# A change to a kernel

A Trainium2 kernel in Tile. Each change is traced through the code before it is run; then its result is given, and at the end why.

## The inputs

From the reference program:

~~~python
D_MODEL = 1024
BATCH = 1
SEQ = 256
DEPTH = 2
N_MIXERS = 2
N_A_LAYERS = (DEPTH + 1) // 2
N_B_LAYERS = DEPTH // 2
N_VRES = max(N_B_LAYERS - 1, 0)
D_FF = 2816
CHUNK = 128
D_SGU = 2 * D_MODEL
SGU_GROUPS = 16
SGU_GROUP_DIM = D_SGU // SGU_GROUPS
RWKV_HEAD = 64
RWKV_HEADS = D_MODEL // RWKV_HEAD
DECAY_LORA = 64
AAA_LORA = 64
MV_LORA = 32
GATE_LORA = 160
GN_EPS = 64e-5
LN_EPS = 1e-5
DN_ALPHA = (2 * DEPTH) ** 0.25
DN_BETA = (8 * DEPTH) ** -0.25
kernel_name = "hybrid_sgu_rwkv7_macaron_deepnorm"
_first_inputs = setup_inputs
_narrow_inputs = setup_inputs
~~~

The reference program's inputs, by name, type and shape:

~~~text
x: float32 [1, 256, 1024]
ln_g: float32 [2, 3, 1024]
ln_b: float32 [2, 3, 1024]
ffn_w_in: float32 [2, 2, 1024, 5632]
ffn_w_out: float32 [2, 2, 2816, 1024]
sgu_w_in: float32 [1, 1024, 4096]
sgu_b_in: float32 [1, 4096]
sgu_ln_g: float32 [1, 2048]
sgu_ln_b: float32 [1, 2048]
sgu_w_sp: float32 [1, 16, 128, 128]
sgu_b_sp: float32 [1, 16, 128]
sgu_w_out: float32 [1, 2048, 1024]
rwkv_mu: float32 [1, 6, 1024]
rwkv_w_rkv: float32 [1, 3, 1024, 1024]
rwkv_w0: float32 [1, 1024]
rwkv_w1: float32 [1, 1024, 64]
rwkv_w2: float32 [1, 64, 1024]
rwkv_a0: float32 [1, 1024]
rwkv_a1: float32 [1, 1024, 64]
rwkv_a2: float32 [1, 64, 1024]
rwkv_v0: float32 [0, 1024]
rwkv_v1: float32 [0, 1024, 32]
rwkv_v2: float32 [0, 32, 1024]
rwkv_g1: float32 [1, 1024, 160]
rwkv_g2: float32 [1, 160, 1024]
rwkv_k_k: float32 [1, 1024]
rwkv_k_a: float32 [1, 1024]
rwkv_r_k: float32 [1, 16, 64]
rwkv_gn_g: float32 [1, 1024]
rwkv_gn_b: float32 [1, 1024]
rwkv_w_o: float32 [1, 1024, 1024]
~~~

## The kernel

This version passes the check below. Parts that the changes do not touch are left out, as marked.

~~~python
import contextlib
import math
import numpy as np
import concourse.bacc as bacc
import concourse.bass as bass
import concourse.tile as tile
from concourse import mybir
from concourse.bass_utils import run_bass_kernel_spmd
F32 = mybir.dt.float32
F32R = mybir.dt.float32r
AF = mybir.ActivationFunctionType
ALU = mybir.AluOpType
AX = mybir.AxisListType
PSUM = bass.MemoryType.PSUM
DRAM = bass.MemoryType.DRAM
PE = mybir.EngineType.PE
SP = mybir.EngineType.SP
ENG = {PE, SP}
P = 128
D = 1024
DFF = 2816
NB = DFF // 256
DSGU = 2048
ALPHA = 4 ** 0.25
LN_EPS = 1e-5
GN_EPS = 64e-5
KAPPA = math.exp(-0.5)
NH = 16
LOAD_AHEAD = 8
SPLIT_AHEAD = 5
NOSYNC = mybir.DependencyInfo(mybir.DependencyClass.NoSync, mybir.DependencyReason.DATA)
ONCE = {"mu", "muT", "bsp", "bspT", "wc"}
N_RAW, N_W, N_WX, N_S4 = 4, 4, 6, 22
AHEAD = 4
def consts():
    i = np.arange(P)
    same = (i[:, None] // 64) == (i[None, :] // 64)
    tri = (same & (i[:, None] <= i[None, :])).astype(np.float32)
    s, t = (i % 64)[:, None], np.arange(64)[None, :]
    mask = np.concatenate([(s < t), (s <= t)], 1).astype(np.float32)
    return {
        "c_ident": np.eye(P, dtype=np.float32),
        "c_tri": tri, "c_mask": mask,
        "c_one": np.ones((1, D), np.float32),
        "c_eye32": np.eye(32, dtype=np.float32).reshape(1, 1024),
    }
class Stream:
    def __init__(self, tc, raw, wh, wl):
        self.tc, self.nc, self.raw, self.wh, self.wl = tc, tc.nc, raw, wh, wl
        self.units, self.loaded, self.done = [], [], []
        self.last, self.shut, self.native = {}, [], set()
        self.ext, self.turn, self.top = None, 0, -1
        self.ring = [None] * (N_W + N_WX)
    def add(self, parts):
        self.units.append(parts)
        return len(self.units) - 1
# ... lines 57 to 65 left out
    def load(self, now, upto=None):
        while len(self.loaded) < (upto or len(self.units)):
# ... lines 68 to 71 left out
            t = self.raw.tile([P, 1024], F32, tag="raw", name=f"raw{v}")
# ... lines 73 to 75 left out
    def advance(self, now, ahead, upto=None):
# ... lines 77 to 80 left out
        while len(self.done) < min(n, self.top + 1 + ahead, len(self.loaded)):
# ... lines 82 to 92 left out
            h = hp.tile([P, 1024], F32R, tag=f"wh{t}", name=f"wh{u}", bufs=1)
            l = lp.tile([P, 1024], F32R, tag=f"wl{t}", name=f"wl{u}", bufs=1)
# ... lines 95 to 100 left out
    def get(self, i):
        return self.done[i]
class Builder:
# ... lines 104 to 116 left out
    def extra(self, kind):
        if self.ext:
            self.ext.close()
        self.ext = contextlib.ExitStack()
        pool = self.ext.enter_context(self.tc.tile_pool(name="ext" + kind, bufs=1, reuse_waits="tile"))
        self.ws.ext = pool if kind == "w" else None
        self.xpool = pool if kind == "s" else None
    def op(self, fn, *keys):
        self.ops.append((fn, keys, self.ahead))
    def flush(self):
        if self.late:
            self.op(self.late)
        self.late = None
    def after(self, inst, other):
        self.tc.add_manual_dep(inst.ins, other.ins.name, NOSYNC, reason="slot")
    def w(self, key):
        return self.ws.get(self.uid[key])
    def run(self, first):
        for i, (_, keys, _) in enumerate(self.ops):
            for k in keys:
                if k not in self.uid:
                    self.uid[k] = self.ws.add(self.defs[k])
                    if k[0] in self.native:
                        self.ws.native.add(self.uid[k])
                self.ws.last[self.uid[k]] = i
        self.ws.load(-1, 2)
        first()
        for i, (fn, keys, ahead) in enumerate(self.ops):
            self.ws.advance(i - 1, ahead, max((self.uid[k] for k in keys), default=None))
            fn()
    def s4(self, name, dt=F32, x=False):
        self.n += 1
        if x:
            return self.xpool.tile([P, 1024], dt, tag="s4x", name=f"{name}_{self.n}", bufs=2 * N_WX)
        return self.sp.tile([P, 1024], dt, tag="s4", name=f"{name}_{self.n}")
    def small(self, name, shape, dt=F32, bufs=2):
        return self.sm.tile(shape, dt, tag=name, name=name, bufs=1 if name in ONCE or name[-1] in "01" else bufs)
    def bank(self, pool, tag, name):
        return pool.tile([P, 512], F32, tag=tag, name=name)
    def mmb(self):
        return self.bank(self.mmp, "mm", "mm")
    def tpb(self):
        return self.bank(self.tp, "tp", "tp")
    def accb(self):
        return self.bank(self.accp, "acc", "acc")
    def mm3(self, out, lh, ll, rh, rl, start, stop):
        mm = self.nc.tensor.matmul
        i = mm(out, lhsT=lh, rhs=rh, start=start, stop=False)
        mm(out, lhsT=lh, rhs=rl, start=False, stop=False)
        mm(out, lhsT=ll, rhs=rh, start=False, stop=stop)
        return i
    def split(self, h, l, src):
        self.nc.scalar.copy(h, src)
        self.nc.vector.tensor_tensor(l, src, h.bitcast(F32), op=ALU.subtract)
    def transpose8(self, src, evac, qs=(0, 1)):
        for q in qs:
            ps = self.tpb()
            for j in range(4):
                k = q * 4 + j
                self.nc.tensor.transpose(ps[:, j * P:(j + 1) * P], src[:, k * P:(k + 1) * P], self.ident)
            evac(q, ps)
    def to_cm(self, src):
        h, l = self.s4("xh", F32R), self.s4("xl", F32R)
        def evac(q, ps):
            s = slice(q * 512, q * 512 + 512)
            self.split(h[:, s], l[:, s], ps)
        self.transpose8(src, evac)
        return h, l
    def bcast(self, src, name):
        t = self.s4(name)
        self.nc.sync.dma_start(t, src.partition_broadcast(P))
        return t
    def load_gb(self, i, j):
        return self.bcast(self.a["ln_g"][i, j], "lng"), self.bcast(self.a["ln_b"][i, j], "lnb")
    def rsqrt(self, v, w):
        rs = self.small("rs", [P, w])
        self.nc.gpsimd.tensor_tensor(rs, v, self.mhalf[:, :w], op=ALU.pow)
        return rs
    def moments(self, st, eps):
        nc = self.nc
        mv = self.small("mv", [P, 2])
        nc.vector.bn_aggr(mv, st)
        ve = self.small("ve", [P, 1])
        nc.vector.tensor_scalar(ve, mv[:, 1:2], eps, None, op0=ALU.add)
        return mv, self.rsqrt(ve, 1)
    def affine(self, y, mv, rs, g, b, out):
        nc = self.nc
        nc.vector.scalar_tensor_tensor(y, y, mv[:, 0:1], g, op0=ALU.subtract, op1=ALU.mult)
        nc.vector.scalar_tensor_tensor(out, y, rs, b, op0=ALU.mult, op1=ALU.add)
    def layer_norm(self, acc, x, c, gb, store=None):
        nc = self.nc
        y = self.s4("y")
        st = self.small("st", [P, 2, 6])
        for n in range(2):
            s = slice(n * 512, n * 512 + 512)
            nc.vector.scalar_tensor_tensor(y[:, s], acc[n], c, x[:, s], op0=ALU.mult, op1=ALU.add)
            nc.vector.bn_stats(st[:, n, :], y[:, s])
        mv, rs = self.moments(st, LN_EPS / (ALPHA * ALPHA))
        xn = self.s4("x")
        for n in range(2):
            s = slice(n * 512, n * 512 + 512)
            self.affine(y[:, s], mv, rs, gb[0][:, s], gb[1][:, s], xn[:, s])
            if store is not None:
                nc.sync.dma_start(store[:, s], xn[:, s])
# ... lines 221 to 233 left out
    def def_cols(self, key, src, cols):
        v = src.rearrange("(k p) f -> p k f", p=P)
        w = 512 // len(cols)
        for u in range(4):
            parts = []
            for i, c in enumerate(cols):
                parts.append((
                    lambda t, i=i, w=w: t.rearrange("p (k g f) -> p k g f", k=2, f=w)[:, :, i, :],
                    v[:, 2 * u:2 * u + 2, c:c + w]))
            self.defs[key, u] = parts
    def keys(self, key):
        return [(key, u) for u in range(4)]
    def def_rows(self, key, src):
        self.defs[key] = [(lambda t: t, src)]
    def proj_both(self, key, xs, done, between=None):
        st = {}
        def go(m, us):
            def f():
                if m not in st:
                    st[m] = self.mmb()
                self.proj(st[m], m, xs()[m], key, us)
                if us[-1] == 3:
                    done(m, st[m])
            return f
# ... lines 258 to 262 left out
        st = {}
        def go(us):
            def f():
                if not st:
                    st[0] = self.mmb()
                self.proj(st[0], m, xs()[m], key, us)
                if us[-1] == 3:
                    done(m, st[0])
            return f
# ... lines 272 to 275 left out
    def ffn(self, i, j, S, hooks=(), store=None):
# ... lines 277 to 284 left out
        st = {"xs": [None, None], "h": {}, "hT": {}, "n": [0, 0]}
        def cm(m):
            def f():
                st["xs"][m] = self.to_cm(S["x"][m])
            return f
        def start():
            st["acc"] = [[self.accb() for n in range(2)] for m in range(2)]
        def done(c):
            def f(m, ps):
                if c not in st["h"]:
                    st["h"][c] = self.s4("h")
                hb = st["h"][c]
                o = m * 512
                nc.scalar.activation(hb[:, o + 256:o + 512], ps[:, 0:256], AF.Silu)
                nc.vector.tensor_tensor(hb[:, o:o + 256], hb[:, o + 256:o + 512], ps[:, 256:512], op=ALU.mult)
            return f
        def T(c):
            def f():
                ps = self.tpb()
                for m in range(2):
                    for k in range(2):
                        o = (k * 2 + m) * P
                        hh = m * 512 + k * P
                        nc.tensor.transpose(ps[:, o:o + P], st["h"][c][:, hh:hh + P], self.ident)
                t = self.s4("hT", F32R)
                self.split(t[:, 0:512], t[:, 512:1024], ps)
                st["hT"][c] = t
            return f
        def O(c, m, ns=(0, 1)):
            def f():
                t = st["hT"][c]
                us = [self.w((tag, "o", c, k)) for k in range(2)]
                for n in ns:
                    s = slice(n * 512, n * 512 + 512)
                    for k in range(2):
                        wh, wl = us[k]
                        o = (k * 2 + m) * P
                        self.mm3(st["acc"][m][n], t[:, o:o + P], t[:, 512 + o:512 + o + P], wh[:, s], wl[:, s],
                                 c == 0 and k == 0, c == NB - 1 and k == 1)
            self.op(f, *[(tag, "o", c, k) for k in range(2)])
        def ln(m):
            def f():
                S["x"][m] = self.layer_norm(st["acc"][m], S["x"][m], 0.5 / ALPHA, st["gb"], store and store[m])
            return f
        def gb():
            st["gb"] = self.load_gb(i, 2 * j)
        xs = lambda: st["xs"]
        if not self.late:
            self.ahead = 0
        self.op(start)
        self.op(cm(0))
        self.ahead = AHEAD
        self.flush()
        self.proj_seq((tag, "i", 0), 0, xs, done(0))
        self.proj_seq((tag, "i", 1), 0, xs, done(1), {1: [cm(1)]})
# ... lines 340 to 342 left out
        for c in range(2, NB):
            if c == 4:
                self.op(gb)
            if hooks and c in (NB - 5, NB - 3):
                self.op(hooks[c == NB - 3])
# ... lines 348 to 354 left out
        L = NB - 1
# ... lines 356 to 365 left out
    def sgu(self, S):
# ... lines 367 to 375 left out
        st = {"xs": [None, None], "p": {}, "pT": {}, "u": {}, "n": [0, 0], "bc": {}}
        def cm(m):
            def f():
                st["xs"][m] = self.to_cm(S["x"][m])
            return f
        def start():
            st["v"] = [[self.s4("vz") for h in range(2)] for m in range(2)]
            st["bv"] = [self.bcast(bin_[DSGU + h * D:DSGU + (h + 1) * D], "bv") for h in range(2)]
            st["vst"] = [self.small(f"vst{m}", [P, 4, 6]) for m in range(2)]
# ... lines 385 to 395 left out
        def start3():
            st["g"] = [self.bcast(a["sgu_ln_g"][0, h * D:(h + 1) * D], "slg") for h in range(2)]
            st["b"] = [self.bcast(a["sgu_ln_b"][0, h * D:(h + 1) * D], "slb") for h in range(2)]
        def start4():
            st["bu"] = [self.bcast(bin_[h * D:(h + 1) * D], "bu") for h in range(2)]
            st["acc"] = [[self.accb() for n in range(2)] for m in range(2)]
        def vdone(p):
            def f(m, ps):
                h, s = p // 2, slice((p % 2) * 512, (p % 2) * 512 + 512)
                v = st["v"][m][h][:, s]
                nc.vector.tensor_tensor(v, ps, st["bv"][h][:, s], op=ALU.add)
                nc.scalar.activation(v, v, AF.Gelu)
                nc.vector.bn_stats(st["vst"][m][:, p, :], v)
            return f
        def vln(m, h):
            def f():
                if h == 0:
                    st["vmom", m] = self.moments(st["vst"][m], LN_EPS)
                mv, rs = st["vmom", m]
                v = st["v"][m][h]
                self.affine(v, mv, rs, st["g"][h], st["b"][h], v)
            return f
        def wspT(h):
            def f():
                def evac(q, ps):
                    nc.scalar.copy(st["wT"][h][:, q * 512:q * 512 + 512], ps)
                self.transpose8(st["wsp"][h], evac)
            return f
        def bspT():
            ps = self.tpb()
            nc.tensor.transpose(ps[:, :16], st["bsn"], self.ident[:16, :16])
            st["bsp"] = self.small("bspT", [P, 16])
            nc.vector.tensor_copy(st["bsp"], ps[:, :16])
        def udone(p):
            def f(m, ps):
                if (p, 0) not in st["u"]:
                    t = self.s4("u")
                    for mm in range(2):
                        st["u"][p, mm] = t[:, mm * 512:mm * 512 + 512]
                u = st["u"][p, m]
                h, s = p // 2, slice((p % 2) * 512, (p % 2) * 512 + 512)
                nc.vector.tensor_tensor(u, ps, st["bu"][h][:, s], op=ALU.add)
                nc.scalar.activation(u, u, AF.Gelu)
            return f
        def M(p):
            def f():
                for m in range(2):
                    ps = self.tpb()
                    for i in range(4):
                        g = 4 * p + i
                        o = slice((g % 8) * P, (g % 8) * P + P)
                        nc.tensor.matmul(ps[:, i * P:i * P + P], lhsT=st["wT"][g // 8][:, o],
                                         rhs=st["v"][m][g // 8][:, o], start=True, stop=True)
                    for i in range(4):
                        g = 4 * p + i
                        s = slice(i * P, i * P + P)
                        u = st["u"][p, m][:, s]
                        nc.vector.scalar_tensor_tensor(u, ps[:, s], st["bsp"][:, g:g + 1], u,
                                                       op0=ALU.add, op1=ALU.mult)
            return f
        def T(p):
            def f():
                for m in range(2):
                    ps = self.tpb()
                    for i in range(4):
                        nc.tensor.transpose(ps[:, i * P:i * P + P], st["u"][p, m][:, i * P:i * P + P], self.ident)
                    t = self.s4("pT", F32R)
                    self.split(t[:, 0:512], t[:, 512:1024], ps)
                    st["pT"][p, m] = t
            return f
        def O(p, i, m):
            def f():
                t = st["pT"][p, m]
                n0 = st["n"][m]
                wh, wl = self.w(("so", 4 * p + i))
                for n in range(2):
                    s = slice(n * 512, n * 512 + 512)
                    self.mm3(st["acc"][m][n], t[:, i * P:i * P + P], t[:, 512 + i * P:512 + i * P + P],
                             wh[:, s], wl[:, s], n0 == 0, n0 == 15)
                st["n"][m] += 1
            self.op(f, ("so", 4 * p + i))
        def ln(m):
            def f():
                S["x"][m] = self.layer_norm(st["acc"][m], S["x"][m], 1.0 / ALPHA, st["gb"])
            return f
        def gb():
            st["gb"] = self.load_gb(0, 1)
        xs = lambda: st["xs"]
        self.op(start)
        self.op(cm(0))
        self.flush()
        self.proj_seq(("sv", 0), 0, xs, vdone(0))
        self.op(start2)
# ... lines 489 to 500 left out
        def group(p, m_, t_):
            for i in range(4):
                O(p, i, 0)
                O(p, i, 1)
                if i == 0:
                    self.op(m_)
                if i == 2:
                    self.op(t_)
        group(0, M(1), T(1))
        self.proj_both(("su", 3), xs, udone(3), {1: [M(2)], 3: [T(2)]})
        self.op(gb)
        self.ahead = 99
        group(1, M(3), T(3))
# ... lines 514 to 528 left out
    def rwkv(self, S):
        nc = self.nc
        a = {k[5:]: v for k, v in self.a.items() if k.startswith("rwkv_")}
        V, G, A = nc.vector, nc.gpsimd, nc.scalar
        mm = nc.tensor.matmul
        rw = lambda n, h, m: ("rw", n, h, m if {(n, 0), (n, 1)} & NATIVE else 0)
        for n in range(3):
            for h in range(2):
                for m in range(2):
                    self.def_cols(rw(n, h, m), a["w_rkv"][0, n], [h * 512])
                    if (n, m) in NATIVE:
                        self.native.add(rw(n, h, m))
        for k in range(8):
            self.def_rows(("rwo", k), a["w_o"][0, k * P:(k + 1) * P, :])
        st = {"xs": {}, "E": {}, "kk": [None, None], "kp": [None, None], "a": [None, None],
              "R": [None, None], "KB": [None] * 4, "KBT": {}, "A": {}, "VU": [None] * 4, "vb": [None, None],
              "sg": [None, None], "Y": {}, "o": {}, "xf": [None, None], "xx": [None, None]}
        def loads():
            mu = st["mu"] = self.small("mu", [48, P])
            nc.sync.dma_start(mu, a["mu"][0].rearrange("n (k p) -> (n k) p", p=P))
            w = st["w1a1"] = self.s4("w1a1")
            w4 = w.rearrange("p (k i e) -> p k i e", k=8, i=2)
            for i, n in enumerate(("w1", "a1")):
                nc.sync.dma_start(w4[:, :, i, :], a[n][0].rearrange("(k p) e -> p k e", p=P))
            for n, b0 in (("w2", "w0"), ("a2", "a0")):
                t = self.s4(n)
                nc.sync.dma_start(t[:64, :], a[n][0])
                nc.sync.dma_start(t[64:65, :], a[b0])
                st[n] = t
        def start():
            mu, w = st["mu"], st["w1a1"]
            w4 = w.rearrange("p (k i e) -> p k i e", k=8, i=2)
            ps = self.tpb()
            nc.tensor.transpose(ps[:, :48], mu, self.ident[:48, :48])
            muT = self.small("muT", [P, 48])
            V.tensor_copy(muT, ps[:, :48])
            wm = self.s4("w1a1m")
            wm4 = wm.rearrange("p (k i e) -> p k i e", k=8, i=2)
            for k in range(8):
                for i in range(2):
                    c = (3 + i) * 8 + k
                    A.activation(wm4[:, k, i, :], w4[:, k, i, :], AF.Copy, scale=muT[:, c:c + 1])
            st["mu"], st["w1a1"] = muT, (w, wm)
        def lora_g():
            st["g1"] = []
            for q in range(2):
                t = self.s4("g1")
                nc.sync.dma_start(t[:, :640].rearrange("p (k e) -> p k e", k=4),
                                  a["g1"][0, q * 512:q * 512 + 512, :].rearrange("(k p) e -> p k e", p=P))
                st["g1"].append(t)
        def lora_g2():
            t = self.s4("g2")
            nc.sync.dma_start(t, a["g2"][0, 0:P, :])
            t2 = self.s4("g2b")
            nc.sync.dma_start(t2[:32, :], a["g2"][0, P:160, :])
            st["g2"] = (t, t2)
        def params(*names):
            def f():
                for n in names:
                    src = a[n][0].rearrange("h j -> (h j)") if n == "r_k" else a[n][0]
                    st[n] = self.bcast(src, n)
            return f
        half = lambda q: slice(q * 512, q * 512 + 512)
        def cm(m, q):
            def f():
                if q == 0:
                    st["xf"][m], st["xx"][m] = self.s4("xf"), self.s4("xx")
                xf, xx = st["xf"][m], st["xx"][m]
                self.transpose8(S["x"][m], lambda q, ps: A.copy(xf[:, half(q)], ps), (q,))
                x3 = xf.rearrange("p (k t) -> p k t", k=8)
                d3 = xx.rearrange("p (k t) -> p k t", k=8)
                k = slice(q * 4, q * 4 + 4)
                V.tensor_tensor(d3[:, k, 1:P], x3[:, k, 0:P - 1], x3[:, k, 1:P], op=ALU.subtract)
                if m == 0:
                    V.tensor_scalar(d3[:, k, 0:1], x3[:, k, 0:1], -1.0, None, op0=ALU.mult)
                else:
                    p3 = st["xf"][0].rearrange("p (k t) -> p k t", k=8)
                    V.tensor_tensor(d3[:, k, 0:1], p3[:, k, P - 1:P], x3[:, k, 0:1], op=ALU.subtract)
            return f
        def mix(n, m, q, out):
            for k in range(4 * q, 4 * q + 4):
                s = slice(k * P, k * P + P)
                V.scalar_tensor_tensor(out[:, s], st["xx"][m][:, s], st["mu"][:, n * 8 + k:n * 8 + k + 1],
                                       st["xf"][m][:, s], op0=ALU.mult, op1=ALU.add)
        def mix_in(n, m, q):
            def f():
                if q == 0:
                    t = st["mix", n, m] = self.s4("mix", x=True)
                    if n > 2 or (n, m) in NATIVE:
                        st["xs"][n, m] = t
                    else:
                        st["xs"][n, m] = self.s4("mh", F32R, x=True), self.s4("ml", F32R, x=True)
                t, xs = st["mix", n, m], st["xs"][n, m]
                mix(n, m, q, t)
                if isinstance(xs, tuple):
                    self.split(xs[0][:, half(q)], xs[1][:, half(q)], t[:, half(q)])
            return f
        def lora1(m):
            def f():
                ps = self.tpb()
                for i, x in enumerate((st["xf"][m], st["xx"][m])):
                    for k in range(8):
                        s = slice(k * P, k * P + P)
                        mm(ps[:, :P], lhsT=st["w1a1"][i][:, s], rhs=x[:, s], start=i + k == 0, stop=i + k == 8)
                th, ah = self.small(f"th{m}", [65, P]), self.small(f"ah{m}", [65, P])
                V.memset(th[64:65, :], 1.0)
                V.memset(ah[64:65, :], 1.0)
                A.activation(th[:64, :], ps[:64, :P], AF.Tanh)
                A.copy(ah[:64, :], ps[64:128, :P])
                st["th", m], st["ah", m] = th, ah
            return f
        def lora2(m, n, name, th):
            def f():
                if n == 0:
                    st[name, m] = self.s4(name)
                ps = self.accb()
                mm(ps, lhsT=st[th, m], rhs=st[name][:65, half(n)], start=True, stop=True)
                A.activation(st[name, m][:, half(n)], ps, AF.Sigmoid)
            return f
        def decay(m, n):
            def f():
                if n == 0:
                    st["E"][m] = [self.s4(e) for e in ("Ep", "Em", "Ex")]
                Ep, Em, Ex = st["E"][m]
                s = half(n)
                ps = self.accb()
                mm(ps, lhsT=self.tri, rhs=st["w2", m][:, s], start=True, stop=True)
                A.activation(Ep[:, s], ps, AF.Exp, scale=-KAPPA)
                A.activation(Em[:, s], ps, AF.Exp, scale=KAPPA)
            return f
        def decay_x(m):
            def f():
                Ep, Em, Ex = st["E"][m]
                for c in range(2):
                    r = c * 64
                    DX.dma_start(Ex[r + 1:r + 64, :], Ep[r:r + 63, :])
                    DX.dma_start(Ex[r:r + 1, :], a_one)
            return f
        def decay_w(m):
            def f():
                if m == 0:
                    st["wc"] = self.small("wc", [P, 4, 8])
                for c in range(2 - m):
                    ch = 2 * m + c
                    DW.dma_start(self.dW[ch:ch + 1, :], st["E"][m][0][c * 64 + 63:c * 64 + 64, :])
                    DW.dma_start(st["wc"][:, ch, :], self.dW[ch].rearrange("(k p) -> p k", p=P))
            return f
        def kdone(h):
            def f(m, ps):
                if h == 0:
                    st["kk"][m], st["kp"][m] = self.s4("kk"), self.s4("kp")
                s = slice(h * 512, h * 512 + 512)
                V.tensor_tensor(st["kk"][m][:, s], ps, st["k_k"][:, s], op=ALU.mult)
                A.copy(st["kp"][m][:, s], ps)
            return f
        heads = lambda t: t.rearrange("p (h j) -> p h j", j=64)
        per_head = lambda t, n=NH: t.unsqueeze(2).broadcast_to([P, n, 64])
        def kprep(m, h):
            def f():
                s = half(h)
                kk, kp, at = st["kk"][m][:, s], st["kp"][m][:, s], st["a2", m][:, s]
                if h == 0:
                    st["sq", m] = self.s4("sq")
                sq = st["sq", m][:, s]
                A.activation(sq, kk, AF.Square)
                ss = self.small("ss", [P, 8])
                V.tensor_reduce(ss, heads(sq), axis=AX.X, op=ALU.add)
                V.tensor_scalar(ss, ss, 1e-24, None, op0=ALU.max)
                rn = self.rsqrt(ss, 8)
                V.scalar_tensor_tensor(sq, at, -1.0, st["k_a"][:, s], op0=ALU.add, op1=ALU.mult)
                V.scalar_tensor_tensor(kp, sq, 1.0, kp, op0=ALU.add, op1=ALU.mult)
                V.tensor_tensor(heads(kk), heads(kk), per_head(rn, 8), op=ALU.mult)
                V.tensor_tensor(at, at, kk, op=ALU.mult)
            return f
        lo, hi = slice(0, 64), slice(64, 128)
        def zb(m, h):
            def f():
                s = half(h)
                Ep, Em, Ex = st["E"][m]
                st["Z", m], st["B", m] = st["kk"][m], st["a2", m]
                kk, bt = st["Z", m][:, s], st["B", m][:, s]
                V.scalar_tensor_tensor(kk, kk, -1.0, Ex[:, s], op0=ALU.mult, op1=ALU.mult)
                V.tensor_tensor(bt, bt, Em[:, s], op=ALU.mult)
            return f
        def kn(m, h):
            def f():
                st["K", m] = st["E"][m][1]
                k = st["K", m][:, half(h)]
                V.tensor_tensor(k, st["kp"][m][:, half(h)], k, op=ALU.mult)
            return f
        def kb(m):
            def f():
                kn, bn = st["K", m], st["B", m]
                k0 = self.s4("KB")
                st["KB"][2 * m] = k0
                G.dma_start(k0[lo, :], kn[lo, :])
                G.dma_start(k0[hi, :], bn[lo, :])
                if m == 0:
                    k1 = self.s4("KB")
                    st["KB"][1] = k1
                    G.dma_start(k1[hi, :], kn[hi, :])
                    G.dma_start(k1[lo, :], bn[hi, :])
            return f
        def rdone(h):
            def f(m, ps):
                if h == 0:
                    st["R"][m] = (st["E"][m][0], self.small(f"bonus{m}", [P, NH]))
                R, bo = st["R"][m]
                rk = self.s4("rk")[:, 0:512]
                s = slice(h * 512, h * 512 + 512)
                V.tensor_tensor(R[:, s], ps, st["E"][m][0][:, s], op=ALU.mult)
                V.tensor_tensor(rk, ps, st["kp"][m][:, s], op=ALU.mult)
                V.tensor_tensor(rk, rk, st["r_k"][:, s], op=ALU.mult)
                V.tensor_reduce(bo[:, h * 8:h * 8 + 8], heads(rk), axis=AX.X, op=ALU.add)
            return f
        def vdone(h):
            def f(m, ps):
                if h == 0:
                    st["vb"][m] = self.s4("vb")
                A.copy(st["vb"][m][:, h * 512:h * 512 + 512], ps)
            return f
        def vu(m, c):
            def f():
                t = st["VU"][2 * m + c] = self.s4("VU")
                r = slice(c * 64, c * 64 + 64)
                A.copy(t[r, :], st["vb"][m][r, :])
            return f
        def bonus(m, n):
            def f():
                if n == 0:
                    st["v", m], st["vb"][m] = st["vb"][m], self.s4("vb")
                v, vb = st["v", m][:, half(n)], st["vb"][m][:, half(n)]
                V.tensor_tensor(heads(vb), heads(v), per_head(st["R"][m][1][:, n * 8:n * 8 + 8], 8), op=ALU.mult)
                V.tensor_tensor(vb, vb, st["gn_b"][:, half(n)], op=ALU.add)
            return f
        def stash(m):
            def f():
                G.dma_start(self.dX[m], S["x"][m])
            return f
        def unstash(m):
            def f():
                S["x"][m] = self.s4("x")
                nc.sync.dma_start(S["x"][m], self.dX[m])
            return f
        def cm_zr(m, z, q):
            def f():
                if z == 0 and q == 0:
                    st["ZR", m] = [self.s4("ZR", x=True) for q in range(2)]
                src = st["R"][m][0] if z else st["Z", m]
                def evac(q, ps):
                    A.copy(st["ZR", m][q].rearrange("p (b c z t) -> p b c z t", b=4, c=2, z=2)[:, :, :, z, :],
                           ps.rearrange("p (b c t) -> p b c t", b=4, c=2))
                self.transpose8(src, evac, (q,))
            return f
        def cm_kb(m, i, q):
            def f():
                if i == 1 and q == 0:
                    st["KBT", m] = [self.s4("KBT") for q in range(2)]
                def evac(q, ps):
                    t = st["KBT", m][q].rearrange("p (b x) -> p b x", b=4)
                    for c in range(2):
                        o = c * P + 64 * (c ^ i)
                        A.copy(t[:, :, o:o + 64], ps.rearrange("p (b x) -> p b x", b=4)[:, :, c * 64:c * 64 + 64])
                self.transpose8(st["KB"[i], m], evac, (q,))
            return f
        def masked(out, ps, mask):
            n = mask.shape[1]
            V.tensor_tensor(out.rearrange("p (h t) -> p h t", t=n), ps.rearrange("p (h t) -> p h t", t=n),
                            mask.unsqueeze(1).broadcast_to([P, 512 // n, n]), op=ALU.mult)
        def ab(m, c):
            def f():
                if c == 0 and m == 0:
                    st["D"], st["Aof"] = self.s4("D"), self.s4("Aof")
                b0 = (m * 16 + c * 8) * 32
                D, Of = (st[k][:, b0:b0 + 256] for k in ("D", "Aof"))
                ps = self.tpb()
                for pr in range(8):
                    for e in range(2):
                        pp = slice(e * 64, e * 64 + 64)
                        o = (pr % 4) * 256 + c * P
                        ob = o + 64 * (1 - c)
                        mm(ps[pp, pr * 64:pr * 64 + 64], lhsT=st["KBT", m][pr // 4][pp, ob:ob + 64],
                           rhs=st["ZR", m][pr // 4][pp, o:o + 64], start=True, stop=True,
                           tile_position=(e * 64, e * 64))
                p3 = ps.rearrange("p (b t) -> p b t", b=8)
                for out, k in ((Of, 32), (D, 0)):
                    V.tensor_tensor(out.rearrange("p (b t) -> p b t", b=8), p3[:, :, k:k + 32],
                                    self.mask[:, k:k + 32].unsqueeze(1).broadcast_to([P, 8, 32]), op=ALU.mult)
                for e in range(2):
                    r = slice(e * 64 + 32, e * 64 + 64)
                    A.copy(D[r, :], Of[r, :])
            return f
        def scores(m, c, q):
            def f():
                ch = 2 * m + c
                if q == 0:
                    st["A"][ch] = [self.s4("A", x=m == 0) for e in range(2)]
                ps = [self.tpb() for e in range(2)]
                for i in range(4):
                    for e in range(2):
                        pp = slice(e * 64, e * 64 + 64)
                        o = i * 256 + c * P
                        mm(ps[e][:, i * P:i * P + P], lhsT=st["KBT", m][q][pp, o:o + P],
                           rhs=st["ZR", m][q][pp, o:o + P], start=True, stop=True, tile_position=(e * 64, 0))
                for e in range(2):
                    masked(st["A"][ch][e][:, q * 512:q * 512 + 512], ps[e], self.mask)
            return f
        def inv_eye():
            st["H"] = self.s4("H")
            nc.sync.dma_start(st["H"], a_eye.partition_broadcast(P))
        def inv_load():
            st["M"] = self.s4("M")
            V.transpose(st["M"].rearrange("p (s t) -> p t s", s=32), st["D"].rearrange("p (b t) -> p t b", b=32))
        def inv_step(s):
            def f():
                if s == 0:
                    st["T1"] = self.small("T1", [P, 256])
                M3, H3 = (st[k].rearrange("p (s t) -> p s t", s=32) for k in "MH")
                n = 31 - s
                hv, tv = H3[:, 0:s + 1, s + 1:32], st["T1"][:, :(s + 1) * n].rearrange("p (s t) -> p s t", t=n)
                V.tensor_tensor(tv, H3[:, 0:s + 1, s:s + 1].broadcast_to([P, s + 1, n]),
                                M3[:, s:s + 1, s + 1:32].broadcast_to([P, s + 1, n]), op=ALU.mult)
                V.tensor_tensor(hv, hv, tv, op=ALU.add)
            return f
        def inv_zero():
            st["Hf"] = [self.s4("Hf", x=True) for m in range(2)]
            for t in st["Hf"]:
                G.memset(t, 0.0)
        def inv_out():
            H = st["H"]
            st["G"] = self.s4("G")
            V.transpose(st["G"].rearrange("p (b s) -> p s b", b=32), H.rearrange("p (s t) -> p s t", s=32))
            st["Hd"] = self.s4("Hd")
            V.transpose(st["Hd"].rearrange("p (b t) -> p t b", b=32), H.rearrange("p (s t) -> p t s", s=32))
        def inv_fill(m):
            def f():
                for blk in (1, 0):
                    for e in range(2):
                        r = slice(e * 64 + blk * 32, e * 64 + blk * 32 + 32)
                        out = st["Hf"][m].rearrange("p (b t) -> p b t", t=64)[r, :, blk * 32:blk * 32 + 32]
                        src = st["Hd"][r, m * 512:m * 512 + 512].rearrange("p (b t) -> p b t", t=32)
                        (A.copy if e else V.tensor_copy)(out, src)
            return f
        def offdiag(m):
            def f():
                if m == 0:
                    st["Q"] = self.s4("Q")
                Q = st["Q"]
                ps = self.tpb()
                for b in range(16):
                    for e in range(2):
                        r0, q0 = e * 64, e * 64 + 32
                        mm(ps[q0:q0 + 32, b * 32:b * 32 + 32], lhsT=st["Aof"][r0:r0 + 32, (m * 16 + b) * 32:(m * 16 + b) * 32 + 32],
                           rhs=st["G"][r0:r0 + 32, (m * 16 + b) * 32:(m * 16 + b) * 32 + 32], start=True, stop=True,
                           tile_position=(r0, q0))
                for e in range(2):
                    q0 = e * 64 + 32
                    A.copy(Q[q0:q0 + 32, m * 512:m * 512 + 512], ps[q0:q0 + 32, :])
            return f
        def offdiag2(m):
            def f():
                Q = st["Q"]
                ps = self.tpb()
                for b in range(16):
                    for e in range(2):
                        q0, d0 = e * 64 + 32, e * 64
                        mm(ps[d0:d0 + 32, b * 32:b * 32 + 32], lhsT=Q[q0:q0 + 32, m * 512 + b * 32:m * 512 + b * 32 + 32],
                           rhs=st["Hd"][q0:q0 + 32, (m * 16 + b) * 32:(m * 16 + b) * 32 + 32], start=True, stop=True,
                           tile_position=(q0, d0))
                for e in range(2):
                    d0 = e * 64
                    (A.copy if e else V.tensor_copy)(
                        st["Hf"][m].rearrange("p (b t) -> p b t", t=64)[d0:d0 + 32, :, 32:64],
                        ps[d0:d0 + 32, :].rearrange("p (b t) -> p b t", t=32))
            return f
        par = lambda h: slice((h % 2) * 64, (h % 2) * 64 + 64)
        col = lambda h: slice((h // 2) * 64, (h // 2) * 64 + 64)
        class Chunk:
            def __init__(c_, ch):
                c_.ch, c_.m, c_.c = ch, ch // 2, ch % 2
                c_.vh = slice(c_.c * 64, c_.c * 64 + 64)
                c_.uh = slice((1 - c_.c) * 64, (1 - c_.c) * 64 + 64)
            def zr(c_, h, z):
                pr = h // 2
                o = (pr % 4) * 256 + c_.c * P + z * 64
                return st["ZR", c_.m][pr // 4][par(h), o:o + 64]
            def at(c_, h, z, rows):
                o = (h // 2) * P + z * 64
                return st["A"][c_.ch][h % 2][rows, o:o + 64]
            def vu(c_, h, rows=slice(None)):
                return st["VU"][c_.ch][rows, h * 64:h * 64 + 64]
            def av(c_):
                ps = self.mmb()
                for h in range(NH):
                    mm(ps[par(h), col(h)], lhsT=c_.at(h, 0, c_.vh), rhs=c_.vu(h, c_.vh), start=True, stop=True,
                       tile_position=(c_.c * 64, (h % 2) * 64))
                X = c_.X = self.small("X", [P, 512])
                A.copy(X, ps)
            def x(c_):
                if c_.ch:
                    ps, S0 = self.mmb(), st["S", c_.ch]
                    for h in range(NH):
                        mm(ps[par(h), col(h)], lhsT=c_.zr(h, 0), rhs=S0[par(h), col(h)], start=True, stop=True,
                           tile_position=((h % 2) * 64, (h % 2) * 64))
                    V.tensor_tensor(c_.X, c_.X, ps, op=ALU.add)
            def rs(c_):
                if c_.c == 0:
                    st["Y"][c_.m] = [self.accb() for e in range(2)]
                if c_.ch:
                    S0 = st["S", c_.ch]
                    for h in range(NH):
                        mm(st["Y"][c_.m][h % 2][c_.vh, col(h)], lhsT=c_.zr(h, 1), rhs=S0[par(h), col(h)],
                           start=h < 2, stop=True, tile_position=((h % 2) * 64, c_.c * 64), skip_group_check=True)
# ... lines 942 to 951 left out
            def s(c_):
# ... lines 953 to 956 left out
                S1 = st["S", c_.ch + 1] = self.small("S", [P, 512])
                wc = st["wc"][:, c_.ch, :].unsqueeze(2).broadcast_to([P, 8, 64])
                s3, p3 = S1.rearrange("p (b i) -> p b i", b=8), ps.rearrange("p (b i) -> p b i", b=8)
                if c_.ch:
                    V.tensor_tensor(S1, ps, st["S", c_.ch], op=ALU.add)
                    V.tensor_tensor(s3, s3, wc, op=ALU.mult)
                else:
                    V.tensor_tensor(s3, p3, wc, op=ALU.mult)
            def y(c_):
                for h in range(NH):
                    mm(st["Y"][c_.m][h % 2][c_.vh, col(h)], lhsT=c_.at(h, 1, slice(None)), rhs=c_.vu(h),
                       start=h < 2 and c_.ch == 0, stop=True, tile_position=(0, c_.c * 64), skip_group_check=True)
        def lora_g1(m):
            def f():
                t = st["xs"][5, m]
                ps = self.tpb()
                for k in range(8):
                    mm(ps[:, :160], lhsT=t[:, k * P:k * P + P], rhs=st["g1"][k // 4][:, (k % 4) * 160:(k % 4) * 160 + 160],
                       start=k == 0, stop=k == 7)
                gs = self.small(f"gs{m}", [P, 160])
                A.activation(gs, ps[:, :160], AF.Sigmoid)
                ps = self.tpb()
                nc.tensor.transpose(ps[:, 0:P], gs[:, 0:P], self.ident)
                nc.tensor.transpose(ps[0:32, P:2 * P], gs[:, P:160], self.ident)
                gT = self.small(f"gT{m}", [P, 2 * P])
                A.copy(gT[:, 0:P], ps[:, 0:P])
                A.copy(gT[0:32, P:2 * P], ps[0:32, P:2 * P])
                st["gT", m] = gT
            return f
        def gate(m, n):
            def f():
                gT = st["gT", m]
                if n == 0:
                    st["g", m] = self.s4("g")
                s = slice(n * 512, n * 512 + 512)
                ps = self.tpb()
                mm(ps, lhsT=gT[:, 0:P], rhs=st["g2"][0][:, s], start=True, stop=False)
                mm(ps, lhsT=gT[0:32, P:2 * P], rhs=st["g2"][1][:32, s], start=False, stop=True)
                A.copy(st["g", m][:, s], ps)
            return f
        def outn(m, e):
            def f():
                if e == 0:
                    st["yc", m], st["on", m] = self.s4("yc"), self.s4("o")
                pe = lambda t: t.rearrange("p (b e j) -> p b e j", b=8, e=2)[:, :, e, :]
                Y = heads(st["Y"][m][e])
                yn, q = pe(st["yc", m]), pe(st["on", m])
                s1 = self.small("sa", [P, 8])
                V.tensor_reduce(s1, Y, axis=AX.X, op=ALU.add)
                V.tensor_scalar(s1, s1, 1.0 / 64, None, op0=ALU.mult)
                V.tensor_tensor(yn, Y, per_head(s1, 8), op=ALU.subtract)
                A.activation(q, yn, AF.Square)
                s2 = self.small("sb", [P, 8])
                V.tensor_reduce(s2, q, axis=AX.X, op=ALU.add)
                V.tensor_scalar(s2, s2, 1.0 / 64, GN_EPS, op0=ALU.mult, op1=ALU.add)
                rs = self.rsqrt(s2, 8)
                V.tensor_tensor(yn, yn, per_head(rs, 8), op=ALU.mult)
            return f
        def outg(m, n):
            def f():
                s = slice(n * 512, n * 512 + 512)
                yn = st["yc", m][:, s]
                V.tensor_tensor(yn, yn, st["gn_g"][:, s], op=ALU.mult)
                V.tensor_tensor(yn, yn, st["vb"][m][:, s], op=ALU.add)
                V.tensor_tensor(st["on", m][:, s], yn, st["g", m][:, s], op=ALU.mult)
            return f
        def out_cm(m, q):
            def f():
                if q == 0:
                    st["o"][m] = self.s4("xh", F32R), self.s4("xl", F32R)
                    st["acc", m] = [self.accb() for n in range(2)]
                h, l = st["o"][m]
                self.transpose8(st["on", m], lambda q, ps: self.split(h[:, half(q)], l[:, half(q)], ps), (q,))
            return f
        def O(k, m):
            def f():
                h, l = st["o"][m]
                wh, wl = self.w(("rwo", k))
                for n in range(2):
                    s = slice(n * 512, n * 512 + 512)
                    self.mm3(st["acc", m][n], h[:, k * P:k * P + P], l[:, k * P:k * P + P], wh[:, s], wl[:, s],
                             k == 0, k == 7)
            return f
        def ln(m):
            def f():
                S["x"][m] = self.layer_norm(st["acc", m], S["x"][m], 1.0 / ALPHA, st["gb"])
            return f
        def gb():
            st["gb"] = self.load_gb(1, 1)
        a_eye, a_one = self.a["c_eye32"][0], self.a["c_one"]
        DX, DW = A, nc.sync
        C = [Chunk(ch) for ch in range(4)]
# ... lines 1049 to 1053 left out
            def f():
                if (key, m) not in acc:
                    acc[key, m] = self.mmb()
                self.proj(acc[key, m], m, st["xs"][n, m], key, us)
                if i == 1:
                    done(m, acc[key, m])
# ... lines 1060 to 1090 left out
        for i in range(31):
            ops[f"i{i}"] = inv_step(i)
        for n in ("k_k", "k_a", "r_k", "gn_b", "gn_g"):
            ops["p:" + n] = params(n)
        ops.update({"iload": inv_load, "ih": inv_eye, "iout": inv_out, "hz": inv_zero, "g1": lora_g, "g2": lora_g2, "gb": gb,
                    "xw": lambda: self.extra("w")})
        def emit(started):
            if not started:
                self.op(loads)
                self.op(start)
            self.ws.shut.append(len(self.ops))
            self.op(lambda: self.extra("s"))
            for t in ORDER.split():
                if t == "flush":
                    self.flush()
                else:
                    self.op(ops[t], *keys.get(t, ()))
            self.late = ops["ln1"]
        return (loads, start), emit
def body(tc, nc, stages, **a):
    with contextlib.ExitStack() as es:
        pool = lambda name, bufs, **k: es.enter_context(tc.tile_pool(name=name, bufs=bufs, **k))
        pools = dict(
            cp=pool("cp", 1), sm=pool("sm", 3),
            wraw=pool("wraw", N_RAW), wwh=pool("wwh", N_W), wwl=pool("wwl", N_W), sp=pool("sp", N_S4),
            accp=pool("accp", 4, space=PSUM), mmp=pool("mmp", 2, space=PSUM), tp=pool("tp", 2, space=PSUM),
        )
        b = Builder(tc, a, pools)
        for n in ("ident", "tri", "mask"):
            setattr(b, n, pools["cp"].tile([P, P], F32, name=n))
        b.mhalf = pools["cp"].tile([P, 16], F32, name="mhalf")
        nc.vector.memset(b.mhalf, -0.5)
        dp = pool("dp", 1, space=DRAM)
        b.dW = dp.tile([4, 1024], F32, name="dW")
        b.dX = dp.tile([2, P, 1024], F32, name="dX")
        x = a["x"].rearrange("b (m p) d -> (b m) p d", p=P)
        o = a["out"].rearrange("b (m p) d -> (b m) p d", p=P)
        S = {"x": []}
        es.enter_context(tc.manual_schedule(engines=ENG))
        for m in range(2):
            S["x"].append(b.s4("x"))
        nc.sync.dma_start(S["x"][0][:, 0:512], x[0][:, 0:512])
        nc.sync.dma_start(b.ident, a["c_ident"])
        nc.sync.dma_start(S["x"][0][:, 512:D], x[0][:, 512:D])
        def rest():
            nc.sync.dma_start(S["x"][1], x[1])
            for n in ("tri", "mask"):
                nc.sync.dma_start(getattr(b, n), a["c_" + n])
        if "rwkv" in stages:
            hooks, emit = b.rwkv(S)
        for s, t in zip(stages, stages[1:] + type(stages)([None])):
            if s[0] == "f":
                b.ffn(int(s[1]), int(s[2]), S, hooks if t == "rwkv" else (), None if t else o)
            elif s == "sgu":
                b.sgu(S)
            else:
                emit(s != stages[0])
        b.flush()
        b.extra("w")
        b.run(rest)
        b.ext.close()
ORDER = """
p:k_k cm00 cm01 l1_0 lw00 mixK00 flush mixK01 K000 K001 cm10 cm11 la00 lw01 dec00 p:k_a dec01 dc0 mixK10 p:gn_g
l1_1 mixV00 la01 la10 lw10 mixK11 K010 kp00 K011 lw11 zb00 kp10 K100 K101 kp01 dec10 zb01 cZ00 K110 hz cB00 dw0
dec11 dc1 K111 zb10 la11 kp11 mixV01 V000 kn10 cB10 mixR00 mixG00 cB01 mixR01 V001 g1 zb11 ih kn11 kn00 cZ01 p:r_k
ab00 R000 mixG01 cZ10 R001 cZ11 cB11 ab01 cR00 mixR10 V100 ab10 ab11 iload i0 i1 i2 i3 R100 i4 i5 cK00 sc000 i6 i7
kn01 R101 dw1 mixV10 cK10 mixV11 mixG10 p:gn_b i8 i9 cR01 V101 i10 i11 cK01 sc001 i12 i13 V010 i14 i15 i16 mixG11 st0
V011 i17 i18 cK11 i19 i20 V110 i21 rs0 kb1 g2 i22 i23 i24 i25 g1_0 i26 i27 kb0 i28 i29 i30 iout V111 vu00 hf0 av0
od0 od1 hf1 sc010 oe0 oe1 mixR11 st1 x0 sc011 u0 vu01 g1_1 gb R010 s0 R011 cR10 av1 vu10 x1 R110 bo00 bo01 u1 rs1 R111
ga00 s1 cR11 sc100 y0 vu11 sc101 y1 av2 ga01 x2 rs2 u2 sc110 un0 on00 on01 og00 y2 bo10 s2 sc111 av3 ga10 og01 x3
rs3 u3 ga11 bo11 y3 oc00 O00 O10 on10 on11 oc01 O20 un1 og10 O30 og11 xw O40 O50 O60 O70 oc10 ln0 oc11 O01 O11 O21
O31 O41 O51 O61 O71
"""
NATIVE = {(0, 0), (0, 1), (2, 0), (2, 1)}
STAGES = ("f00", "sgu", "f01", "f10", "rwkv", "f11")
def kernel(**inputs):
    arrays = {k: np.asarray(v) for k, v in inputs.items()}
    arrays = {k: v for k, v in arrays.items() if v.size}
    arrays.update(consts())
    nc = bacc.Bacc("TRN2", target_bir_lowering=False, num_devices=1)
    aps = {}
    for k, v in arrays.items():
        aps[k] = nc.dram_tensor(k, list(v.shape), mybir.dt.from_np(v.dtype), kind="ExternalInput").ap()
    shape = arrays["x"].shape
    aps["out"] = nc.dram_tensor("out", list(shape), F32, kind="ExternalOutput").ap()
    with tile.TileContext(nc) as tc:
        body(tc, nc, STAGES, **aps)
    r = run_bass_kernel_spmd(nc, [arrays], core_ids=[0])
    return r.results[0]["out"]
~~~

## The check

Each version is built for the chip and then run in the instruction-level simulator with its race detector on. The run must end, and the outputs must be finite and agree with the reference within bounds. A version can fail by a data race, a semaphore race, a deadlock, NaN or inf, wrong values, a read of memory that it has not written, or a refusal by the build. The simulator fills memory that was never written with NaN and refuses most reads of bytes that still belong to an earlier tile. Tile gives a tile its slot at its first write; tiles of one tag take their slots in the order in which the code first writes them, while other ready work may be reordered; a deadlock over slots is found when the kernel is built. The race detector takes semaphore waits and drains, with what follows from them, as order. Queue order serves between TensorE's matmuls and transposes, except in the row-tile case below; on another engine it does not order a compute instruction's write after an earlier compute instruction's read, whatever the distance. It also counts as data races, when nothing orders them, two engines on one PSUM bank and 32-partition quadrant, reads included; two matmuls from different row tiles of one tiling mode into one bank and quadrant; and two Pool instructions in which different Q7 cores both read or both write the same 16 partitions, the cores being counted from each operand's start partition. A wait on an engine's compute instruction covers its earlier compute instructions. Most reads of SBUF or PSUM bytes last written under another tensor's name are refused, padding included.

## Change 1, to the kernel above

~~~diff
--- before.py
+++ after.py
@@ -608,8 +608,8 @@
         def mix(n, m, q, out):
             for k in range(4 * q, 4 * q + 4):
                 s = slice(k * P, k * P + P)
-                V.scalar_tensor_tensor(out[:, s], st["xx"][m][:, s], st["mu"][:, n * 8 + k:n * 8 + k + 1],
-                                       st["xf"][m][:, s], op0=ALU.mult, op1=ALU.add)
+                behind(V.scalar_tensor_tensor(out[:, s], st["xx"][m][:, s], st["mu"][:, n * 8 + k:n * 8 + k + 1],
+                                              st["xf"][m][:, s], op0=ALU.mult, op1=ALU.add))
         def mix_in(n, m, q):
             def f():
                 if q == 0:
@@ -736,7 +736,7 @@
                 R, bo = st["R"][m]
                 rk = self.s4("rk")[:, 0:512]
                 s = slice(h * 512, h * 512 + 512)
-                V.tensor_tensor(R[:, s], ps, st["E"][m][0][:, s], op=ALU.mult)
+                behind(V.tensor_tensor(R[:, s], ps, st["E"][m][0][:, s], op=ALU.mult))
                 V.tensor_tensor(rk, ps, st["kp"][m][:, s], op=ALU.mult)
                 V.tensor_tensor(rk, rk, st["r_k"][:, s], op=ALU.mult)
                 V.tensor_reduce(bo[:, h * 8:h * 8 + 8], heads(rk), axis=AX.X, op=ALU.add)
@@ -793,8 +793,8 @@
             return f
         def masked(out, ps, mask):
             n = mask.shape[1]
-            V.tensor_tensor(out.rearrange("p (h t) -> p h t", t=n), ps.rearrange("p (h t) -> p h t", t=n),
-                            mask.unsqueeze(1).broadcast_to([P, 512 // n, n]), op=ALU.mult)
+            behind(V.tensor_tensor(out.rearrange("p (h t) -> p h t", t=n), ps.rearrange("p (h t) -> p h t", t=n),
+                                   mask.unsqueeze(1).broadcast_to([P, 512 // n, n]), op=ALU.mult))
         def ab(m, c):
             def f():
                 if c == 0 and m == 0:
@@ -848,8 +848,11 @@
                 hv, tv = H3[:, 0:s + 1, s + 1:32], st["T1"][:, :(s + 1) * n].rearrange("p (s t) -> p s t", t=n)
                 V.tensor_tensor(tv, H3[:, 0:s + 1, s:s + 1].broadcast_to([P, s + 1, n]),
                                 M3[:, s:s + 1, s + 1:32].broadcast_to([P, s + 1, n]), op=ALU.mult)
-                V.tensor_tensor(hv, hv, tv, op=ALU.add)
-            return f
+                st["step"] = V.tensor_tensor(hv, hv, tv, op=ALU.add)
+            return f
+        def behind(inst):
+            if "step" in st:
+                self.after(inst, st["step"])
         def inv_zero():
             st["Hf"] = [self.s4("Hf", x=True) for m in range(2)]
             for t in st["Hf"]:
@@ -1153,10 +1156,10 @@
 p:k_k cm00 cm01 l1_0 lw00 mixK00 flush mixK01 K000 K001 cm10 cm11 la00 lw01 dec00 p:k_a dec01 dc0 mixK10 p:gn_g
 l1_1 mixV00 la01 la10 lw10 mixK11 K010 kp00 K011 lw11 zb00 kp10 K100 K101 kp01 dec10 zb01 cZ00 K110 hz cB00 dw0
 dec11 dc1 K111 zb10 la11 kp11 mixV01 V000 kn10 cB10 mixR00 mixG00 cB01 mixR01 V001 g1 zb11 ih kn11 kn00 cZ01 p:r_k
-ab00 R000 mixG01 cZ10 R001 cZ11 cB11 ab01 cR00 mixR10 V100 ab10 ab11 iload i0 i1 i2 i3 R100 i4 i5 cK00 sc000 i6 i7
-kn01 R101 dw1 mixV10 cK10 mixV11 mixG10 p:gn_b i8 i9 cR01 V101 i10 i11 cK01 sc001 i12 i13 V010 i14 i15 i16 mixG11 st0
-V011 i17 i18 cK11 i19 i20 V110 i21 rs0 kb1 g2 i22 i23 i24 i25 g1_0 i26 i27 kb0 i28 i29 i30 iout V111 vu00 hf0 av0
-od0 od1 hf1 sc010 oe0 oe1 mixR11 st1 x0 sc011 u0 vu01 g1_1 gb R010 s0 R011 cR10 av1 vu10 x1 R110 bo00 bo01 u1 rs1 R111
+ab00 R000 mixG01 cZ10 R001 cZ11 cB11 ab01 cR00 mixR10 ab10 ab11 iload i0 i1 R100 mixV10 i2 i3 cK00 sc000 i4 mixV11 i5
+cK10 i6 V100 i7 i8 kn01 i9 V101 i10 i11 i12 R101 dw1 p:gn_b cK01 i13 i14 i15 cR01 V010 i16 i17 i18 sc001 st0 i19 i20
+V011 cK11 i21 i22 rs0 kb1 g2 V110 i23 i24 i25 g1_0 i26 i27 i28 i29 i30 kb0 iout V111 vu00 hf0 av0
+od0 od1 hf1 sc010 oe0 oe1 mixG10 mixG11 mixR11 st1 x0 sc011 u0 vu01 g1_1 gb R010 s0 R011 cR10 av1 vu10 x1 R110 bo00 bo01 u1 rs1 R111
 ga00 s1 cR11 sc100 y0 vu11 sc101 y1 av2 ga01 x2 rs2 u2 sc110 un0 on00 on01 og00 y2 bo10 s2 sc111 av3 ga10 og01 x3
 rs3 u3 ga11 bo11 y3 oc00 O00 O10 on10 on11 oc01 O20 un1 og10 O30 og11 xw O40 O50 O60 O70 oc10 ln0 oc11 O01 O11 O21
 O31 O41 O51 O61 O71
~~~

### Trace

1. The diff, hunk by hunk.
   - `mix`: each `V.scalar_tensor_tensor` is passed to `behind`. Same operands and tiles (tag `s4x`).
   - `rdone`: the product into `R[:, s]` goes through `behind`. It reads an `mm` bank.
   - `masked`: the mask multiply goes through `behind`. It reads a `tp` bank and writes an `A` tile.
   - `inv_step`: the add is kept in `st["step"]`; `behind(inst)` is defined and calls `self.after`.
   - `ORDER`: R100 and mixV10 go before i2, mixV11 earlier, V100 and V101 after R100, R101 after i12, cR01 and sc001 later, V110 later among the steps, and mixG10/mixG11 from the step region to behind oe1. Tags involved: `s4x` (12 slots), `s4` (22), `mm` and `tp` (2 banks each).

2. Is `behind` bound and legal where it is called? It is a local of `rwkv`, as are `mix`, `rdone` and `masked`; these run from `run`, after `rwkv` has returned, so the closure is filled. Before i0 is traced, `"step" in st` is false and nothing happens. Afterwards `self.after(inst, st["step"])` adds a NOSYNC edge between two `V` instructions. Both sides come from `V.*` builders, so the edge stays on one engine. No operand changes.

3. Can the new edges close a cycle? An edge runs from the latest traced step to a later traced instruction. Step s reads `M`, `H`, `T1`. `M` comes from `iload`, which reads `D` from ab00, ab01, ab10, ab11, all traced before i0; `H` comes from ih's DMA and from earlier steps. No step reads a mix, an `R` or an `A` tile. For example masked of sc000 follows i3, mixV11 follows i4, R101's product follows i12, sc001 follows i18, mixG10 follows i30. Every edge points forward, and the step chain depends on none of their targets.

4. Does each moved read follow its writer? Keys read as in the printed signatures.
   - cK00 and sc000 stay after cR00, cZ00, cB00; cK10 follows kn10.
   - kn01 now precedes cK01, which reads `st["K", 0]` half 1. Before that, kn01 reads `kp` and multiplies into `Em`; R101 reads `kp` unchanged.
   - cR01 follows R101, which writes R half 1. sc001 follows cK01, cR01, cZ01, cB01.
   - V010, V011 follow mixV10, mixV11. V110, V111 likewise.
   - g1_1 follows mixG10, mixG11; R010 follows mixR11. mixG10 still comes with q == 0 before mixG11, so the tile exists.
   All written under their own names; this closes.

5. Slots of `s4x`, in first-write order: K0 mix, mh, ml (1–3); K1 the same (4–6), with mixV00 (7) near them; ZR0a (8); Hf two (9, 10); R0 (11); G0 (12); ZR0b (13); ZR1a, ZR1b (14, 15); R1 (16). Up to here nothing is moved. New continuation: V1 from mixV10 (17), A0 two from sc000 (18, 19), A1 two from sc010 (20, 21), G1 from mixG10 (22). K tiles 1–6 end by K111, earlier.

6. At mixV10 the live tiles are 7 to 16, ten of them, because V0 lasts to V101 and R0 to R101. V1 makes eleven. sc000's first `masked` takes the twelfth. Its second `masked`, for e = 1, would be the thirteenth: is that a deadlock? It must wait for V0, whose last readers are V101's matmuls, later on the manually ordered TensorE queue. So the path from sc000 to V101 decides it.

7. That path on TensorE: sc000's eight matmuls (two `tp` banks), cK10, V100, V101.
   - cK10 asks for one `tp` bank. `masked` e = 0 has its slot and frees the first bank; the second stays held by e = 1. cK10 takes the freed one, evacuated by `A.copy` into the existing `KBT` tiles.
   - i4 to i9 and kn01 use no PSUM.
   - V100 asks for an `mm` bank. R100 holds one until R101; the other is free. V101 continues V100's bank and `vdone` copies into `vb`, first written at V001.
   Nothing here needs the second `masked`. V101 ends, V0 is released, tile 19 gets its slot, and the bank is freed. The next `tp` user, cK01, comes after V101.
   Does VectorE block on the waiting instruction? Ready work there may be reordered, the steps hold no dependence on it, and mixV11 writes a tile that already has its slot. The wait ends.

8. Tiles 20 and 21 at sc010: R0 ended at R101, G0 at g1_0, V1 at V111, all printed earlier. Live: 8, 9, 10, 13, 14, 15, 16, 18, 19, nine. Two more give eleven, and G1 gives twelve exactly. No wait on a later reader arises, so g1_1 finds its tile.

9. `mm` banks further on: R100 and V100 overlap, V101 then R101 release both; V010–V011 uses one, V110–V111 one. av0 comes after V111. R101's bank waits for a product behind i12, which needs no matmul after R101. At most two are held.

10. `tp` after sc001: both banks wait for `masked` behind i18; cK11 waits for one. i18 waits for no TensorE work after sc001, so the banks come free.

11. `s4` order around the moves: rk of R101, `gn_b`, `vb` of V011, `KB`, `g2`. The same order as before. kn01, cK00, sc000, V101 still precede `gn_b`; cR01, cK01, sc001, st0 still precede V011. `xf`/`xx` of m = 1 were already held to mixR11, so mixG10/11 just before it extend nothing. The releases before each first write are kept.

12. Weights: uids are given in operation order by `run`, and R100, V100, V101, R101 use each their own units, since native keys carry `m`. Consumption stays in uid order. The lines of `advance` and `load` are partly left out, so their ring is not judged further.

13. Values and races: no arithmetic changes; data dependences and their waits are still Tile's, and the NOSYNC edge only adds order. Two vector instructions gain no new memory overlap.

14. Weighing: no fault follows from the printed lines. The riskiest place is the thirteenth `s4x` tile, A[0][1] in sc000, closed by V101 being reachable with one `tp` bank and one `mm` bank. Residual risk is a slot deadlock through left-out stream lines. The forecast is a pass.

Verdict before the run: it passes the check (chance of passing: 77 in 100).

### Result

The version deadlocked.

~~~text
DeadlockException: Deadlock detected!
Tile M_192_6407 (needed by I-6408, InstStreamTranspose from kernel.py::841) is waiting for a slot of tag 's4' of pool 'sp' (bufs=22); all of that tag's slots are held by Aof_187_6263, D_186_6262, Em_154_5916, Em_169_6106, Ep_153_5915, Ep_168_6105, H_184_6250, KBT_175_6139, KBT_176_6140, KBT_177_6204, KBT_178_6205, a2_152_5908, a2_162_5974, g1_182_6244, g1_183_6246, gn_g_160_5941, kp_149_5887, kp_166_6037, r_k_185_6260, vb_181_6238, xf_150_5890, xx_151_5891.
Tile raw268_6475 (needed by I-6476, InstDMACopy from kernel.py::74) is waiting for a slot of tag 'raw' of pool 'wraw' (bufs=4); all of that tag's slots are held by raw264_6316, raw265_6318, raw266_6419, raw267_6421.
Tile tp_6461 (needed by I-6462, InstMatmult from kernel.py::176) is waiting for a slot of tag 'tp' (without tag= or offset=, a tile's tag is its name) of pool 'tp' (bufs=2); all of that tag's slots are held by tp_6441, tp_6442.
If the tiles on a line above must be live at the same time, raise bufs= for their tag or give some of them another tag.
  line 1179, in kernel: with tile.TileContext(nc) as tc:
~~~

## Trying a fix

At `iload`, `M_192` finds all 22 `s4` slots held. Only `Ep_153` could free one without a later `s4` tile or inversion step: R101's product, then cR01. The new `behind` calls close that way. mixV10 waits for i1, sc000's masks for i3, R101's product for i12, and every step needs `M_192`. The masks keep `tp_6441` and `tp_6442`, so cK10 waits on `tp_6461`; the `raw268` line is likely a follower. `xf_150` and `xx_151` are shut too: mixG10 and mixG11 now follow A1's `s4x` tiles, whose sc010 follows av0 and od0, which need later `s4` tiles. A repair can give `M_192` a slot outside the loop; this one also frees the pair before kb0. `gn_g_160` is unused until og00, so its load moves; both mixes go straight behind i30.

~~~diff
--- before.py
+++ after.py
@@ -1154,11 +1154,11 @@
         b.ext.close()
 ORDER = """
-p:k_k cm00 cm01 l1_0 lw00 mixK00 flush mixK01 K000 K001 cm10 cm11 la00 lw01 dec00 p:k_a dec01 dc0 mixK10 p:gn_g
+p:k_k cm00 cm01 l1_0 lw00 mixK00 flush mixK01 K000 K001 cm10 cm11 la00 lw01 dec00 p:k_a dec01 dc0 mixK10
 l1_1 mixV00 la01 la10 lw10 mixK11 K010 kp00 K011 lw11 zb00 kp10 K100 K101 kp01 dec10 zb01 cZ00 K110 hz cB00 dw0
 dec11 dc1 K111 zb10 la11 kp11 mixV01 V000 kn10 cB10 mixR00 mixG00 cB01 mixR01 V001 g1 zb11 ih kn11 kn00 cZ01 p:r_k
 ab00 R000 mixG01 cZ10 R001 cZ11 cB11 ab01 cR00 mixR10 ab10 ab11 iload i0 i1 R100 mixV10 i2 i3 cK00 sc000 i4 mixV11 i5
 cK10 i6 V100 i7 i8 kn01 i9 V101 i10 i11 i12 R101 dw1 p:gn_b cK01 i13 i14 i15 cR01 V010 i16 i17 i18 sc001 st0 i19 i20
-V011 cK11 i21 i22 rs0 kb1 g2 V110 i23 i24 i25 g1_0 i26 i27 i28 i29 i30 kb0 iout V111 vu00 hf0 av0
-od0 od1 hf1 sc010 oe0 oe1 mixG10 mixG11 mixR11 st1 x0 sc011 u0 vu01 g1_1 gb R010 s0 R011 cR10 av1 vu10 x1 R110 bo00 bo01 u1 rs1 R111
+V011 cK11 i21 i22 rs0 kb1 g2 V110 i23 i24 i25 g1_0 i26 i27 i28 i29 i30 mixG10 mixG11 kb0 iout V111 vu00 hf0 av0
+od0 od1 hf1 sc010 oe0 oe1 mixR11 st1 x0 sc011 u0 vu01 g1_1 p:gn_g gb R010 s0 R011 cR10 av1 vu10 x1 R110 bo00 bo01 u1 rs1 R111
 ga00 s1 cR11 sc100 y0 vu11 sc101 y1 av2 ga01 x2 rs2 u2 sc110 un0 on00 on01 og00 y2 bo10 s2 sc111 av3 ga10 og01 x3
 rs3 u3 ga11 bo11 y3 oc00 O00 O10 on10 on11 oc01 O20 un1 og10 O30 og11 xw O40 O50 O60 O70 oc10 ln0 oc11 O01 O11 O21
~~~

With `gn_g` absent, 21 tiles are held at `iload` and M takes the last slot. All steps can then run, so every `behind` edge resolves. kb1 and `g2` reach 22; kb0 uses slots from M, `xf` and `xx`; Q reaches 22 again. G1 finds an `s4x` slot after V101 and R101, and A1 follows g1_0 and V111. The late `gn_g` load comes after oe1. The left-out weight stream remains the main risk. Chance of passing: 77 in 100.

The patched version passed the check.

The pass confirms that the two moves together clear the deadlock with every `behind` edge kept; neither was tested alone, and nothing ran on a chip. It cures the fault for the check. It gives up the early `gn_g` load and the late place of mixG10 and mixG11.

## Why change 1 failed

The deciding rule is that a tile's wait for a slot is an ordering edge like any other: an instruction placed behind a step may not be the one whose completion frees the slot that the step's input needs. The rule comes from the `s4` line of the message, read with the `behind` calls.

`xf` and `xx` of m = 1 show the shortest cycle. Their last reader is `mixR11`, and `ORDER` prints it after i30, so the new edge ties their release to the steps that read `M`.

Before the change no edge tied a mix or R101's product to a step. VectorE is not in `ENG`, so the m = 1 mixes could run ahead of `iload`. In `rdone` R101's product comes before the first write of `rk`, so cR01 could free `Ep` of m = 0 as well. That these releases served `M` is inferred from the code, not printed by a run.

On a chip. The build stops while the instructions are being ordered, so no program exists and nothing reaches a chip.

The trace in hindsight. Step 3 is the first to go wrong. It concluded "Every edge points forward" from data dependences alone, leaving out the slot edges from `M` back to the instructions that free `s4` tiles. Step 5 counted `s4x` carefully, but no step counted `s4` at `M`. With the two `x` tiles taken as freed by stash DMAs that run early, that count gives 22 without `M`.

Step 11 treated a place in `ORDER` as a release time: "xf/xx of m = 1 were already held to mixR11, so mixG10/11 just before it extend nothing". Before the change VectorE could take `mixR11` early; the new edge made its place binding. The move of the two mixes does extend the pair as well: G1's first write now comes after those of A1's `s4x` tiles, and sc010, which writes them, follows av0 and od0, which need later `s4` tiles. The step also says V101 "still" precedes `gn_b`; in the earlier `ORDER`, `p:gn_b` came before V101.

Step 7 let "`masked` e = 0" free a bank, though both `masked` calls were newly tied to i3, and it took mixV11's tile as already having its slot, though mixV10 was tied to i1. Steps 9 and 10 let PSUM banks come free behind i12 and i18, but neither can run without `M`. In the patched version `M` has its slot at `iload`, so those releases can happen with the edges in place.

To carry over. When a change adds ordering edges behind a chain of steps, count the live tiles of every tag from which the chain's own inputs take slots, and check that no needed slot is released only by an instruction now placed behind that chain.
